# Adaptive-norm block: conv, attention and gated recurrence, then an MLP

A Trainium2 kernel in Tile, and a series of changes to it. Each change is traced through the code, then its result is given.

The kernel streams weight chunks through `run`, which loads each chunk on the sync queue. The adaptive-norm chunks go to the vector engine unsplit; the others are split into high and low float32r parts, which the job multiplies on the tensor engine into PSUM banks (`psg`, and `psd` for the down matrix). Four `xT` tiles are normalised and modulated into eight `hT` tiles, and the first projections are summed strip by strip into `acc0`. Convolution, attention and recurrence are Python generators in `side`, and `work` advances them by a cost budget after each job. Their outputs are projected, gated, merged and sent through `wo`, then through the up and down matrices, with `x2` parked in DRAM in between. The framework derives every wait from the tile accesses, and the large tiles share 27 slots of tag `s4`.

## The inputs

The reference program's inputs, by name, type and shape:

~~~text
x: float32 [1, 256, 2048]
c: float32 [1, 2048]
rel_bias: float32 [32, 12]
hgrn_lb_logits: float32 [1, 1024]
w_ada: float32 [1, 2048, 12288]
b_ada: float32 [1, 12288]
mix_norm_pre: float32 [1, 2048]
mix_norm_post: float32 [1, 2048]
w_in: float32 [1, 2048, 7936]
w_gate: float32 [1, 2048, 6144]
b_gate: float32 [1, 6144]
hgrn_norm_w: float32 [1, 128]
conv_w: float32 [1, 31, 768]
conv_b: float32 [1, 768]
conv_ln_g: float32 [1, 768]
conv_ln_b: float32 [1, 768]
w_a_out: float32 [1, 1024, 2048]
w_b_out: float32 [1, 256, 2048]
w_c_out: float32 [1, 768, 2048]
w_o: float32 [1, 2048, 2048]
mlp_norm_pre: float32 [1, 2048]
mlp_norm_post: float32 [1, 2048]
w_up: float32 [1, 2048, 8192]
w_down: float32 [1, 8192, 2048]
~~~

## The kernel

This version passes the check below.

~~~python
from contextlib import ExitStack
import numpy as np
import concourse.bass as bass
import concourse.tile as tile
from concourse import mybir
from concourse._compat import with_exitstack
F32 = mybir.dt.float32
F32R = mybir.dt.float32r
I32 = mybir.dt.int32
U8 = mybir.dt.uint8
AF = mybir.ActivationFunctionType
ALU = mybir.AluOpType
AX = mybir.AxisListType
PSUM = bass.MemoryType.PSUM
DRAM = bass.MemoryType.DRAM
P = 128
D = 2048
S = 256
KT = D // P
EPS = 1e-6
TINY = 1e-30
NEG = -1e30
U0 = 10
STRIPS = [[0], [1], [2, 3], [4, 5], [6, 7]]
VEC = {}
_o = 0
for _n, _w in (("c", 16), ("lb", 8), ("bsc1", 16), ("bsh1", 16), ("bsh2", 16), ("bsc2", 16),
               ("n1", 16), ("n2", 16), ("bg", 48), ("cw", 186), ("cb", 6), ("lng", 6), ("lnb", 6),
               ("hw", 1)):
    VEC[_n] = (_o, _o + _w)
    _o += _w
NVEC = _o
@with_exitstack
def hybrid_block(ctx: ExitStack, tc: tile.TileContext, a, out, dbg=None):
    nc = tc.nc
    dbg = dbg or {}
    cst = ctx.enter_context(tc.tile_pool(name="cst", bufs=1))
    s4p = ctx.enter_context(tc.tile_pool(name="s4p", bufs=1))
    wp = ctx.enter_context(tc.tile_pool(name="wp", bufs=1))
    sm = ctx.enter_context(tc.tile_pool(name="sm", bufs=1))
    dram = ctx.enter_context(tc.tile_pool(name="dram", bufs=1, space=DRAM))
    main_ps = ExitStack()
    psg = main_ps.enter_context(tc.tile_pool(name="psg", bufs=3, space=PSUM))
    psm = main_ps.enter_context(tc.tile_pool(name="psm", bufs=2, space=PSUM))
    cnt = [0]
    def nm(s):
        cnt[0] += 1
        return f"{s}_{cnt[0]}"
    NS4 = 27
    def s4(shape, dt=F32):
        return s4p.tile(shape, dt, tag="s4", name=nm("s4"), bufs=NS4)
    NS2 = 11
    def s2(shape, dt=F32):
        return sm.tile(shape, dt, tag="s2", name=nm("s2"), bufs=NS2)
    def small(shape, tag, bufs=2, dt=F32):
        return sm.tile(shape, dt, tag=tag, name=nm(tag), bufs=bufs)
    def bank():
        return psm.tile([P, 512], F32, tag="m", name=nm("m"))
    def dump(name, ap):
        if name in dbg:
            nc.sync.dma_start(dbg[name], ap)
    vec = cst.tile([P, NVEC], F32, name="vec")
    nc.sync.dma_start(vec, a["vec"])
    def V(n):
        lo, hi = VEC[n]
        return vec[:, lo:hi]
    ident = cst.tile([P, P], F32, name="ident")
    ones = cst.tile([P, P], F32, name="ones")
    masks = cst.tile([P, 7, 64], U8, name="masks")
    raw_n, hi_n, lo_n = 6, 6, 6
    def load(src, shape):
        t = wp.tile(shape, F32, tag="raw", name=nm("raw"), bufs=raw_n)
        nc.sync.dma_start(t, src.rearrange("p (a b) -> p a b", a=shape[1]))
        return t
    def split(raw, shape):
        h = wp.tile(shape, F32R, tag="hi", name=nm("hi"), bufs=hi_n)
        l = wp.tile(shape, F32R, tag="lo", name=nm("lo"), bufs=lo_n)
        nc.scalar.copy(h, raw)
        nc.vector.tensor_sub(l, raw, h.bitcast(F32))
        return h, l
    side = []
    def add_side(prio, gen):
        side.append((prio, len(side), gen))
        side.sort(key=lambda e: e[:2])
    def work(budget):
        while side and budget > 0:
            e = side[0]
            try:
                budget -= next(e[2])
            except StopIteration:
                side.remove(e)
    class Job:
        def __init__(self, src, shape, fn, ada=False, budget=1.3):
            self.src, self.shape, self.fn, self.ada, self.budget = src, shape, fn, ada, budget
            self.raw = self.hl = None
    def run(jobs, la=5, sa=3):
        n = len(jobs)
        for i in range(n + 0):
            for k in range(i, min(n, i + la + 1)):
                if jobs[k].raw is None:
                    jobs[k].raw = load(jobs[k].src, jobs[k].shape)
            for k in range(i, min(n, i + sa + 1)):
                if jobs[k].hl is None and not jobs[k].ada:
                    jobs[k].hl = split(jobs[k].raw, jobs[k].shape)
            j = jobs[i]
            if j.ada:
                j.fn(j.raw)
            else:
                j.fn(*j.hl)
            work(j.budget)
    def rsqrt(dst, src, scale, shape):
        if shape[1] > 8:
            v, y, t = s2(shape), s2(shape, I32), s2(shape)
        else:
            v, y, t = small(shape, "rv", bufs=1), small(shape, "ry", bufs=1, dt=I32), small(shape, "rt", bufs=1)
        nc.vector.tensor_scalar(v, src, scale, EPS, op0=ALU.mult, op1=ALU.add)
        nc.vector.tensor_scalar(y, v.bitcast(I32), 1, None, op0=ALU.logical_shift_right)
        nc.vector.tensor_scalar(y, y, -1.0, float(0x5F3759DF), op0=ALU.mult, op1=ALU.add)
        yf = y.bitcast(F32)
        for it in range(3):
            nc.vector.scalar_tensor_tensor(t, yf, -0.5, yf, op0=ALU.mult, op1=ALU.mult)
            nc.vector.tensor_mul(t, t, v)
            nc.vector.scalar_tensor_tensor(dst if it == 2 else yf, t, 1.5, yf, op0=ALU.add, op1=ALU.mult)
    def mm_a(ps, h, l, na, ah, al, first, last):
        for i in range(na):
            f, e = first and i == 0, last and i == na - 1
            for j in range(h.shape[2] // P):
                o = ps[:, j // 2, (j % 2) * S:(j % 2 + 1) * S]
                w = slice(j * P, (j + 1) * P)
                b0, b1 = j % 2 == 0, j % 2 == 1
                nc.tensor.matmul(o, h[:, i, w], ah[i], start=f and b0, stop=False, skip_group_check=True)
                nc.tensor.matmul(o, h[:, i, w], al[i], start=False, stop=False, skip_group_check=True)
                nc.tensor.matmul(o, l[:, i, w], ah[i], start=False, stop=e and b1, skip_group_check=True)
    def mm_b(ps, h, l, na, ah, al, first, last, tts=(0, 1)):
        n = h.shape[2]
        for i in range(na):
            f, e = first and i == 0, last and i == na - 1
            for t in tts:
                o = ps[:, t, :n]
                tk = slice(t * P, (t + 1) * P)
                nc.tensor.matmul(o, ah[i][:, tk], h[:, i, :], start=f, stop=False)
                nc.tensor.matmul(o, ah[i][:, tk], l[:, i, :], start=False, stop=False)
                nc.tensor.matmul(o, al[i][:, tk], h[:, i, :], start=False, stop=e)
    def ps_unit():
        return psg.tile([P, 2, 512], F32, tag="g", name=nm("g"))
    cact = cst.tile([P, 16], F32, name="cact")
    nc.scalar.activation(cact, V("c"), AF.Sigmoid)
    nc.vector.tensor_mul(cact, cact, V("c"))
    def ada_jobs(unit, finish, budget=0.0):
        st = {}
        def fn(raw, ch):
            if ch == 0:
                st["acc"] = s2([P, 512])
                nc.vector.tensor_scalar(st["acc"], raw[:, 0, :], cact[:, 0:1], None, op0=ALU.mult)
            else:
                nc.vector.scalar_tensor_tensor(st["acc"], raw[:, 0, :], cact[:, 2 * ch:2 * ch + 1], st["acc"],
                                               op0=ALU.mult, op1=ALU.add)
            nc.vector.scalar_tensor_tensor(st["acc"], raw[:, 1, :], cact[:, 2 * ch + 1:2 * ch + 2], st["acc"],
                                           op0=ALU.mult, op1=ALU.add)
            if ch == 7:
                finish(st["acc"])
        return [Job(a["wada"][unit * 8 + ch], [P, 2, 512], lambda r, ch=ch: fn(r, ch), ada=True, budget=budget)
                for ch in range(8)]
    def ada_cols(acc, kt, scale_col, shift_col, bsc, bsh, nw):
        ps = bank()
        for j in range(4):
            nc.tensor.matmul(ps[:, j:j + 1], acc[:, j * P:(j + 1) * P], ones[:, 0:1], start=True, stop=True)
        t = small([P, 2], "adat", bufs=2)
        nc.vector.tensor_add(t, ps[:, 0:2], V(bsc)[:, kt:kt + 2])
        nc.vector.scalar_tensor_tensor(scale_col[:, kt:kt + 2], t, 1.0, V(nw)[:, kt:kt + 2], op0=ALU.add, op1=ALU.mult)
        nc.vector.tensor_add(shift_col[:, kt:kt + 2], ps[:, 2:4], V(bsh)[:, kt:kt + 2])
    sc1 = cst.tile([P, 16], F32, name="sc1")
    sh1 = cst.tile([P, 16], F32, name="sh1")
    sc2 = cst.tile([P, 16], F32, name="sc2")
    sh2 = cst.tile([P, 16], F32, name="sh2")
    xT = []
    hT = []
    rbc = cst.tile([P, S], F32, name="rbc")
    def load_x():
        for q in range(4):
            t = s4([P, 4, S])
            nc.scalar.dma_start(t, a["xT"][:, q * 4:(q + 1) * 4, :])
            xT.append(t)
        ps = bank()
        for q in range(4):
            sq = s4([P, 4, S])
            nc.scalar.activation(sq, xT[q], AF.Square)
            for k in range(4):
                nc.tensor.matmul(ps[:, :S], ones, sq[:, k, :], start=q == 0 and k == 0, stop=q == 3 and k == 3)
        rsqrt(rbc, ps[:, :S], 1.0 / D, [P, S])
        for q in range(4):
            nc.vector.tensor_mul(xT[q], xT[q], rbc[:, None, :].to_broadcast([P, 4, S]))
    def make_h(acc, j):
        ada_cols(acc, 2 * j, sc1, sh1, "bsc1", "bsh1", "n1")
        t = s4([P, 2, 2, S], F32R)
        f = s2([P, 2, S])
        for i in range(2):
            kt = 2 * j + i
            nc.scalar.activation(f[:, i, :], xT[kt // 4][:, kt % 4, :], AF.Identity,
                                 scale=sc1[:, kt:kt + 1], bias=sh1[:, kt:kt + 1])
        nc.scalar.copy(t[:, 0], f)
        nc.vector.tensor_sub(t[:, 1], f, t[:, 0].bitcast(F32))
        hT.append(t)
    def h_hi(kt):
        return hT[kt // 2][:, 0, kt % 2, :]
    def h_lo(kt):
        return hT[kt // 2][:, 1, kt % 2, :]
    acc0 = [None] * U0
    pst = {}
    def start_job(u, s, ch, nch, kt0):
        last_strip = s == len(STRIPS) - 1
        def fn(h, l):
            if ch == 0:
                pst[u] = ps_unit()
            ps = pst[u]
            kts = [kt0 + 2 * ch, kt0 + 2 * ch + 1]
            mm_a(ps, h, l, 2, [h_hi(k) for k in kts], [h_lo(k) for k in kts], ch == 0, ch == nch - 1)
            if ch == nch - 1:
                if s == 0:
                    acc0[u] = s4([P, 4, S])
                    nc.scalar.copy(acc0[u].rearrange("p a b -> p (a b)"), ps.rearrange("p a b -> p (a b)"))
                else:
                    av = acc0[u].rearrange("p a b -> p (a b)")
                    nc.vector.tensor_add(av, ps.rearrange("p a b -> p (a b)"), av)
                if last_strip:
                    after_start(u)
        return Job(a["w1"][u * 8 + kt0 // 2 + ch], [P, 2, 512], fn, budget=1.3 if last_strip else 0.0)
    yv = [None] * 3
    ycT = [None] * 3
    def conv_gen(i):
        t = acc0[i]
        sg = s4([P, 2, S])
        nc.scalar.activation(sg, t[:, 2:4, :], AF.Sigmoid)
        u = s4([P, 2, S + 30])
        nc.vector.memset(u[:, :, 0:30], 0.0)
        nc.vector.tensor_mul(u[:, :, 30:], t[:, 0:2, :], sg)
        yield 0.8
        yv[i] = s4([P, 2, S])
        y = yv[i]
        for j in range(2):
            ct = 2 * i + j
            w = V("cw")[:, ct * 31:(ct + 1) * 31]
            nc.vector.tensor_scalar(y[:, j, :], u[:, j, 0:S], w[:, 0:1], V("cb")[:, ct:ct + 1],
                                    op0=ALU.mult, op1=ALU.add)
            for k in range(1, 31):
                nc.vector.scalar_tensor_tensor(y[:, j, :], u[:, j, k:k + S], w[:, k:k + 1], y[:, j, :],
                                               op0=ALU.mult, op1=ALU.add)
                yield 0.4
    def ln_gen():
        CW = 768
        ps = bank()
        for i in range(3):
            for j in range(2):
                nc.tensor.matmul(ps[:, :S], ones, yv[i][:, j, :], start=i + j == 0, stop=i == 2 and j == 1)
        mean = s2([P, S])
        nc.scalar.mul(mean, ps[:, :S], 1.0 / CW)
        yield 0.1
        ps2 = bank()
        for i in range(3):
            nc.vector.tensor_sub(yv[i], yv[i], mean[:, None, :].to_broadcast([P, 2, S]))
            sq = s4([P, 2, S])
            nc.scalar.activation(sq, yv[i], AF.Square)
            for j in range(2):
                nc.tensor.matmul(ps2[:, :S], ones, sq[:, j, :], start=i + j == 0, stop=i == 2 and j == 1)
            yield 0.6
        r = s2([P, S])
        rsqrt(r, ps2[:, :S], 1.0 / CW, [P, S])
        yield 4.0
        for i in range(3):
            y = yv[i]
            nc.vector.tensor_mul(y, y, r[:, None, :].to_broadcast([P, 2, S]))
            sg = s4([P, 2, S])
            for j in range(2):
                ct = 2 * i + j
                nc.scalar.activation(y[:, j, :], y[:, j, :], AF.Identity, scale=V("lng")[:, ct:ct + 1],
                                     bias=V("lnb")[:, ct:ct + 1])
            nc.scalar.activation(sg, y, AF.Sigmoid)
            yield 0.6
            nc.vector.tensor_mul(y, y, sg)
            t = s4([P, 2, 2, S], F32R)
            nc.scalar.copy(t[:, 0], y)
            nc.vector.tensor_sub(t[:, 1], y, t[:, 0].bitcast(F32))
            ycT[i] = t
            yield 1.2
        for i in range(3):
            dump(f"yc{i}", ycT[i][:, 0].bitcast(F32).rearrange("p a b -> p (a b)"))
    omlb = cst.tile([P, 8], F32, name="omlb")
    lbt = cst.tile([P, 8], F32, name="lbt")
    def lower_bounds():
        e = small([P, 8], "lbe", bufs=2)
        nc.vector.tensor_sub(e, V("lb"), V("lb"))
        nc.scalar.activation(e, e, AF.Exp)
        r = small([P, 8], "lbe", bufs=2)
        nc.vector.reciprocal(r, e)
        nc.vector.tensor_mul(e, e, r)
        nc.vector.tensor_sub(e, e, e)
        nc.vector.tensor_scalar(e, e, 0.0, None, op0=ALU.max)
        nc.vector.tensor_scalar(omlb, e, -1.0, 1.0, op0=ALU.mult, op1=ALU.add)
        nc.vector.tensor_scalar(lbt, e, TINY, None, op0=ALU.add)
    hg = {}
    def hgrn_prep(half):
        F = s4([P, 4, S])
        Q = s4([P, 4, S])
        K = s4([P, 4, S])
        hg[half] = [F, Q, K]
        for i in range(2):
            t = acc0[3 + 2 * half + i]
            z, qp = t[:, 0:2, :], t[:, 2:4, :]
            hs = slice(2 * i, 2 * i + 2)
            nc.scalar.activation(F[:, hs, :], z, AF.Sigmoid)
            nc.scalar.activation(K[:, hs, :], z, AF.Sigmoid, scale=-1.0)
            nc.scalar.activation(Q[:, hs, :], qp, AF.Sigmoid)
            for j in range(2):
                h = 4 * half + 2 * i + j
                nc.vector.tensor_scalar(F[:, 2 * i + j, :], F[:, 2 * i + j, :], omlb[:, h:h + 1], lbt[:, h:h + 1],
                                        op0=ALU.mult, op1=ALU.add)
                nc.vector.tensor_scalar(K[:, 2 * i + j, :], K[:, 2 * i + j, :], omlb[:, h:h + 1], None, op0=ALU.mult)
            yield 1.0
            nc.vector.tensor_mul(Q[:, hs, :], Q[:, hs, :], qp)
            yield 0.6
    vt = [None] * 6
    def vcol(c, n):
        u, o = divmod(c, 512)
        assert o + n <= 512
        return vt[u][:, :, o:o + n]
    yaT = [None] * 4
    def hgrn_levels(half):
        F, Q, K = hg[half]
        A = s4([P, 2, 4, P])
        for tl in range(2):
            ps = bank()
            for h in range(4):
                nc.tensor.matmul(ps[:, h * P:(h + 1) * P], K[:, h, tl * P:(tl + 1) * P], Q[:, h, tl * P:(tl + 1) * P],
                                 start=True, stop=True)
            nc.vector.tensor_mul(A[:, tl], ps.rearrange("p (h t) -> p h t", h=4),
                                 ident[:, None, :].to_broadcast([P, 4, P]))
            yield 0.6
        nc.vector.tensor_mul(Q, Q, F)
        yield 1.1
        TT = s4([P, 1024])
        T, toff = F, 0
        for lv in range(7):
            m = 1 << lv
            ps = bank()
            for tl in range(2):
                for h in range(4):
                    odd = Q[:, h, tl * P:(tl + 1) * P].rearrange("p (b two m) -> p b two m", two=2, m=m)[:, :, 1, :]
                    o = ps[:, (tl * 4 + h) * 64:(tl * 4 + h + 1) * 64].rearrange("p (b m) -> p b m", m=m)
                    nc.tensor.matmul(o, K[:, h, tl * P:(tl + 1) * P], odd, start=True, stop=True)
            Av = A.rearrange("p l h t -> p (l h) t").rearrange("p a (b two m) -> p a b two m", two=2, m=m)[:, :, :, 1, :]
            mk = masks[:, lv, None, :].to_broadcast([P, 8, 64]).rearrange("p a (b m) -> p a b m", m=m)
            nc.vector.copy_predicated(Av, mk, ps.rearrange("p (a b m) -> p a b m", a=8, m=m))
            yield 0.6
            nb = S // (2 * m)
            Qv = Q.rearrange("p h (b two m) -> p h b two m", two=2, m=m)
            Kv = K.rearrange("p h (b two m) -> p h b two m", two=2, m=m)
            Tv = T.rearrange("p h (b two) -> p h b two", two=2)
            te = Tv[:, :, :, 0:1].to_broadcast([P, 4, nb, m])
            to = Tv[:, :, :, 1:2].to_broadcast([P, 4, nb, m])
            nc.vector.tensor_mul(Qv[:, :, :, 1, :], Qv[:, :, :, 1, :], te)
            nc.vector.tensor_mul(Kv[:, :, :, 0, :], Kv[:, :, :, 0, :], to)
            yield 1.2
            if lv < 6:
                T2 = TT[:, toff:toff + 4 * nb].rearrange("p (h b) -> p h b", h=4)
                toff += 4 * nb
                nc.vector.tensor_mul(T2, Tv[:, :, :, 0], Tv[:, :, :, 1])
                T = T2
                yield 0.3
        A2 = s4([P, 4, P])
        ps = bank()
        for h in range(4):
            nc.tensor.matmul(ps[:, h * P:(h + 1) * P], K[:, h, 0:P], Q[:, h, P:S], start=True, stop=True)
        nc.scalar.copy(A2.rearrange("p h t -> p (h t)"), ps)
        yield 0.1
        O = s4([P, 2, 512])
        ss = small([P, 8], "hss", bufs=1)
        for tl in range(2):
            ps = bank()
            for h in range(4):
                v = vcol(768 + (4 * half + h) * P, P)
                o = ps[:, h * P:(h + 1) * P]
                nc.tensor.matmul(o, A[:, tl, h, :], v[:, tl, :], start=True, stop=tl == 0)
                if tl == 1:
                    nc.tensor.matmul(o, A2[:, h, :], v[:, 0, :], start=False, stop=True)
            nc.scalar.copy(O[:, tl, :], ps)
            jk = s2([P, P])
            for h in range(4):
                nc.scalar.activation(jk, O[:, tl, h * P:(h + 1) * P], AF.Square,
                                     accum_out=ss[:, tl * 4 + h:tl * 4 + h + 1])
            yield 0.1
        r = small([P, 8], "hr", bufs=1)
        rsqrt(r, ss, 1.0 / P, [P, 8])
        yield 1.0
        Ov = O.rearrange("p l (h v) -> p (l h) v", h=4)
        nc.vector.tensor_mul(Ov, Ov, r[:, :, None].to_broadcast([P, 8, P]))
        yield 1.1
        hg[half] = O
    def hgrn_out(half):
        O = hg[half]
        for i in range(2):
            g = vcol(1792 + (2 * half + i) * 256, 256)
            sg = s4([P, 2, 256])
            nc.scalar.activation(sg, g, AF.Sigmoid)
            nc.vector.tensor_mul(sg, sg, g)
            yield 0.6
            nc.vector.tensor_mul(O[:, :, i * 256:(i + 1) * 256], O[:, :, i * 256:(i + 1) * 256], sg)
            yield 0.6
            ps = bank()
            for h in range(2):
                for tl in range(2):
                    c = i * 256 + h * P
                    nc.tensor.transpose(ps[:, h * S + tl * P:h * S + (tl + 1) * P], O[:, tl, c:c + P], ident)
            t = s4([P, 2, 2, S], F32R)
            psv = ps.rearrange("p (h t) -> p h t", h=2)
            hw = V("hw")
            nc.scalar.activation(t[:, 0], psv, AF.Copy, scale=hw)
            nc.vector.scalar_tensor_tensor(t[:, 1], psv, hw, t[:, 0].bitcast(F32), op0=ALU.mult, op1=ALU.subtract)
            yaT[2 * half + i] = t
            dump(f"ya{2 * half + i}", t[:, 0].bitcast(F32).rearrange("p a b -> p (a b)"))
            yield 0.6
    bsc = dram.tile([12, 384], F32, name="bias_scratch")
    brep = dram.tile([12, P, 384], F32, name="bias_rows")
    def bias_repeat():
        for h in range(12):
            b0 = bsc[h:h + 1, :]
            nc.scalar.dma_start(brep[h], bass.AP(tensor=b0.tensor, offset=b0.offset, ap=[[0, P], [1, 384]]))
    def bias_rows():
        tb = s2([P, 3, 32])
        nc.gpsimd.memset(tb, 0.0)
        nc.gpsimd.memset(tb[32:33], NEG)
        for g in range(3):
            nc.scalar.dma_start(tb[0:32, g, 0:4], a["rel_bias"][:, 4 * g:4 * g + 4])
        for g in range(3):
            oh = s2([P, 384])
            nc.scalar.dma_start(oh, a["onehot"][:, g, :])
            ps = bank()
            nc.tensor.matmul(ps[0:32, 0:384], tb[:, g, :], oh, start=True, stop=True)
            br = s2([32, 384])
            nc.scalar.copy(br, ps[0:32, 0:384])
            nc.scalar.dma_start(bsc[4 * g:4 * g + 4, :], br[0:4, :])
    ybT = []
    yb = {}
    def attn_gen(slot):
        if slot == 0:
            yb["t"] = s4([P, 2, 256])
        bt = s4([P, 3, S])
        for g in range(3):
            b0 = brep[4 * g + slot]
            src = bass.AP(tensor=b0.tensor, offset=b0.offset + 127, ap=[[383, P], [1, S]])
            nc.scalar.dma_start(bt[:, g, :], src)
        pp = (slot % 2) * 64
        pr = slice(pp, pp + 64)
        jq, jk = slot // 2, 2 + slot // 2
        z = small([P, 2], "z", bufs=2)
        pso = bank()
        for tt in range(2):
            n = P * (tt + 1)
            L = s4([P, 3, n])
            gs = [(0, 1, 2)] if tt == 0 else [(0, 1), (2,)]
            for gg in gs:
                ps = bank()
                for x, g in enumerate(gg):
                    nc.tensor.matmul(ps[:, x * n:(x + 1) * n], acc0[7 + g][pr, jq, tt * P:(tt + 1) * P],
                                     acc0[7 + g][pr, jk, 0:n], start=True, stop=True)
                k = len(gg)
                nc.vector.scalar_tensor_tensor(L[:, gg[0]:gg[0] + k, :], ps[:, :k * n].rearrange("p (g s) -> p g s", g=k),
                                               0.125, bt[:, gg[0]:gg[0] + k, S - n:S], op0=ALU.mult, op1=ALU.add)
                yield 0.6
            mx = small([P, 1], "mx", bufs=2)
            nc.vector.tensor_reduce(mx, L.rearrange("p g s -> p (g s)"), axis=AX.X, op=ALU.max, negate=True)
            nc.scalar.activation(L, L, AF.Exp, bias=mx, accum_out=z[:, tt:tt + 1])
            yield 0.9
            nsb = tt + 1
            for g in range(3):
                if g == 0 or tt == 1 and g == 2:
                    pt_ps = bank()
                    pT = s4([P, 4, P])
                    q = 0
                for sb in range(nsb):
                    nc.tensor.transpose(pt_ps[:, q * P:(q + 1) * P], L[:, g, sb * P:(sb + 1) * P], ident)
                    q += 1
                if g == 2 or tt == 1 and g == 1:
                    nc.scalar.copy(pT[:, :q, :].rearrange("p a b -> p (a b)"), pt_ps[:, :q * P])
                    g0 = 0 if (tt == 0 or g == 1) else 2
                    for x in range(q):
                        gx, sb = g0 + x // nsb, x % nsb
                        v = vcol(gx * 256 + slot * 64, 64)
                        nc.tensor.matmul(pso[:, tt * 64:(tt + 1) * 64], pT[:, x, :], v[:, sb, :],
                                         start=gx == 0 and sb == 0, stop=gx == 2 and sb == nsb - 1)
                    yield 0.1
        rz = small([P, 2], "z", bufs=2)
        nc.vector.reciprocal(rz, z)
        for tt in range(2):
            nc.vector.tensor_scalar(yb["t"][:, tt, slot * 64:(slot + 1) * 64], pso[:, tt * 64:(tt + 1) * 64],
                                    rz[:, tt:tt + 1], None, op0=ALU.mult)
        yield 0.4
        if slot == 3:
            ps = bank()
            for j in range(2):
                for tt in range(2):
                    nc.tensor.transpose(ps[:, j * S + tt * P:j * S + (tt + 1) * P], yb["t"][:, tt, j * P:(j + 1) * P], ident)
            t = s4([P, 2, 2, S], F32R)
            psv = ps.rearrange("p (a b) -> p a b", a=2)
            nc.scalar.copy(t[:, 0], psv)
            nc.vector.tensor_sub(t[:, 1], psv, t[:, 0].bitcast(F32))
            ybT.append(t)
            dump("yb", t[:, 0].bitcast(F32).rearrange("p a b -> p (a b)"))
            yield 0.6
    def after_start(u):
        if u < 3:
            add_side(6 + u, conv_gen(u))
            if u == 2:
                add_side(9, ln_gen())
    nc.sync.dma_start(ones, a["ones"])
    first = ada_jobs(0, lambda acc: make_h(acc, 0))
    jobs = first
    load_x()
    lower_bounds()
    nc.scalar.dma_start(ident, a["ident"])
    mkf = s2([P, 7, 64])
    nc.scalar.dma_start(mkf, a["masks"])
    nc.gpsimd.tensor_copy(masks, mkf)
    bias_rows()
    kt0 = 0
    for s, st in enumerate(STRIPS):
        nch = len(st)
        gj = [start_job(u, s, ch, nch, kt0) for u in range(U0) for ch in range(nch)]
        aj = []
        if s + 1 < len(STRIPS):
            for j in STRIPS[s + 1]:
                aj += ada_jobs(j, lambda acc, j=j: make_h(acc, j))
        na, ng = len(aj), len(gj)
        ia = 0
        for ig, g in enumerate(gj):
            while ia < na and ia * ng <= ig * na:
                jobs.append(aj[ia])
                ia += 1
            jobs.append(g)
        jobs += aj[ia:]
        kt0 += 2 * nch
    def v_job(u, ch, half):
        nch = 4 if half else 8
        nk = 4 if half else 2
        def fn(h, l):
            if ch == 0:
                pst["v"] = ps_unit()
                if u == 0:
                    bias_repeat()
            kts = [ch * nk + i for i in range(nk)]
            mm_b(pst["v"], h, l, nk, [h_hi(k) for k in kts], [h_lo(k) for k in kts], ch == 0, ch == nch - 1)
            if ch == nch - 1:
                n = 256 if half else 512
                vt[u] = s4([P, 2, n])
                nc.scalar.copy(vt[u], pst["v"][:, :, :n])
                dump(f"v{u}", vt[u].rearrange("p a b -> p (a b)"))
                if u == 1:
                    for sl in range(4):
                        add_side(0, attn_gen(sl))
                if u == 2:
                    add_side(1, hgrn_prep(0))
                    add_side(2, hgrn_levels(0))
                if u == 4:
                    add_side(3, hgrn_out(0))
                    add_side(4, hgrn_prep(1))
                    add_side(4, hgrn_levels(1))
                if u == 5:
                    add_side(5, hgrn_out(1))
        return Job(a["wv"][u * 8 + ch], [P, nk, 256] if half else [P, 2, 512], fn)
    for u in range(5):
        jobs += [v_job(u, ch, False) for ch in range(8)]
    jobs += [v_job(5, ch, True) for ch in range(4)]
    gates = {}
    def gate_job(b, n, ch):
        def fn(h, l):
            if ch == 0:
                pst["gt"] = ps_unit()
            kts = [2 * ch, 2 * ch + 1]
            mm_a(pst["gt"], h, l, 2, [h_hi(k) for k in kts], [h_lo(k) for k in kts], ch == 0, ch == 7)
            if ch == 7:
                gates[b, n] = s4([P, 4, S])
                for j in range(4):
                    c = b * 16 + n * 4 + j
                    nc.scalar.activation(gates[b, n][:, j, :], pst["gt"][:, j // 2, (j % 2) * S:(j % 2 + 1) * S],
                                         AF.Sigmoid, bias=V("bg")[:, c:c + 1])
        return Job(a["wg"][(b * 4 + n) * 8 + ch], [P, 2, 512], fn)
    G1 = [None] * 4
    G2 = [None] * 4
    def g_finish(G, i, nw, off):
        def fin(acc):
            br = s2([1, 512])
            nc.scalar.dma_start(br, a["b_g"][off:off + 1, i * 512:(i + 1) * 512])
            nc.vector.tensor_add(acc[0:1, :], acc[0:1, :], br)
            ps = bank()
            nc.tensor.matmul(ps, ones, acc, start=True, stop=True)
            G[i] = s2([P, 512])
            nb = s2([P, 512])
            src = a[nw][0:1, i * 512:(i + 1) * 512]
            nc.scalar.dma_start(nb, bass.AP(tensor=src.tensor, offset=src.offset, ap=[[0, P], [1, 512]]))
            nc.vector.tensor_mul(G[i], ps, nb)
        return fin
    gj = [gate_job(b, n, ch) for n in range(4) for b in range(3) for ch in range(8)]
    merged = [None] * 4
    mhl = [None] * 4
    def act_of(ki):
        if ki < 4:
            return yaT[ki]
        if ki == 4:
            return ybT[0]
        return ycT[ki - 5]
    def proj_job(n, ki):
        b = 0 if ki < 4 else (1 if ki == 4 else 2)
        first, last = ki in (0, 4, 5), ki in (3, 4, 7)
        def fn(h, l):
            if first:
                pst["pj"] = ps_unit()
            t = act_of(ki)
            mm_a(pst["pj"], h, l, 2, [t[:, 0, 0, :], t[:, 0, 1, :]], [t[:, 1, 0, :], t[:, 1, 1, :]], first, last)
            if last:
                g = gates[b, n]
                gv = g.rearrange("p a b -> p (a b)")
                nc.vector.tensor_mul(gv, pst["pj"].rearrange("p a b -> p (a b)"), gv)
                if b == 0:
                    merged[n] = g
                else:
                    nc.vector.tensor_add(merged[n], merged[n], g)
                if b == 2:
                    mh = s4([P, 4, S], F32R)
                    ml = s4([P, 4, S], F32R)
                    nc.scalar.copy(mh, merged[n])
                    nc.vector.tensor_sub(ml, merged[n], mh.bitcast(F32))
                    mhl[n] = (mh, ml)
                    dump(f"mg{n}", merged[n].rearrange("p a b -> p (a b)"))
        return Job(a["wp"][n * 8 + ki], [P, 2, 512], fn)
    pj = [proj_job(n, ki) for n in range(4) for ki in range(8)]
    x2 = [None] * 4
    ss1 = cst.tile([P, 2, 4], F32, name="ss1")
    ss2 = cst.tile([P, 2, 4], F32, name="ss2")
    r1 = cst.tile([P, 2], F32, name="r1")
    r2 = cst.tile([P, 2], F32, name="r2")
    TAIL = 6
    def post_o(n, tts):
        ps = pst["o"]
        for t in tts:
            jk = s2([P, 512])
            nc.scalar.activation(jk, ps[:, t, :], AF.Square, accum_out=ss1[:, t, n:n + 1])
            nc.vector.tensor_mul(x2[n][:, t, :], ps[:, t, :], G1[n])
    h2 = []
    def make_h2(t):
        s = small([P, 1], "ssum", bufs=2)
        nc.vector.tensor_reduce(s, ss1[:, t, :], axis=AX.X, op=ALU.add)
        rsqrt(r1[:, t:t + 1], s, 1.0 / D, [P, 1])
        for n in range(4):
            nc.vector.scalar_tensor_tensor(x2[n][:, t, :], x2[n][:, t, :], r1[:, t:t + 1], xr[n][:, t, :],
                                           op0=ALU.mult, op1=ALU.add)
            jk = s2([P, 512])
            nc.scalar.activation(jk, x2[n][:, t, :], AF.Square, accum_out=ss2[:, t, n:n + 1])
        s = small([P, 1], "ssum", bufs=2)
        nc.vector.tensor_reduce(s, ss2[:, t, :], axis=AX.X, op=ALU.add)
        rsqrt(r2[:, t:t + 1], s, 1.0 / D, [P, 1])
        for n in range(4):
            xn = s2([P, 512])
            nc.vector.tensor_scalar(xn, x2[n][:, t, :], r2[:, t:t + 1], None, op0=ALU.mult)
            ps = bank()
            for k in range(4):
                nc.tensor.transpose(ps[:, k * P:(k + 1) * P], xn[:, k * P:(k + 1) * P], ident)
            f = s2([P, 4, P])
            for k in range(4):
                kt = 4 * n + k
                if k % 2:
                    nc.scalar.activation(f[:, k, :], ps[:, k * P:(k + 1) * P], AF.Identity,
                                         scale=sc2[:, kt:kt + 1], bias=sh2[:, kt:kt + 1])
                else:
                    nc.vector.tensor_scalar(f[:, k, :], ps[:, k * P:(k + 1) * P], sc2[:, kt:kt + 1], sh2[:, kt:kt + 1],
                                            op0=ALU.mult, op1=ALU.add)
            for q in range(2):
                if t == 0:
                    h2.append(s4([P, 2, 2, S], F32R))
                d = h2[2 * n + q]
                nc.scalar.copy(d[:, 0, :, t * P:(t + 1) * P], f[:, 2 * q:2 * q + 2, :])
                nc.vector.tensor_sub(d[:, 1, :, t * P:(t + 1) * P], f[:, 2 * q:2 * q + 2, :],
                                     d[:, 0, :, t * P:(t + 1) * P].bitcast(F32))
    xr = [None] * 4
    hold = []
    x2d = dram.tile([P, 2, D], F32, name="x2_scratch")
    def o_job(n, ch):
        def mm(h, l, c, tts):
            kts = [2 * c, 2 * c + 1]
            mm_b(pst["o"], h, l, 2, [mhl[k // 4][0][:, k % 4, :] for k in kts],
                 [mhl[k // 4][1][:, k % 4, :] for k in kts], c == 0, c == 7, tts)
        def fn(h, l):
            if ch == 0:
                pst["o"] = ps_unit()
                x2[n] = s4([P, 2, 512])
                xr[n] = s4([P, 2, 512])
                nc.scalar.dma_start(xr[n], a["x"][:, :, n * 512:(n + 1) * 512])
            if n < 3 or ch < 8 - TAIL:
                mm(h, l, ch, (0, 1))
                if ch == 7:
                    post_o(n, (0, 1))
                return
            hold.append((h, l, ch))
            if ch == 7:
                for t in range(2):
                    for hh, ll, c in hold:
                        mm(hh, ll, c, (t,))
                    post_o(n, (t,))
                    make_h2(t)
                for i in range(4):
                    nc.scalar.dma_start(x2d[:, :, i * 512:(i + 1) * 512], x2[i])
                for i in range(4):
                    dump(f"x2{i}", x2[i].rearrange("p a b -> p (a b)"))
        return Job(a["wo"][n * 8 + ch], [P, 2, 512], fn)
    oj = [o_job(n, ch) for n in range(4) for ch in range(8)]
    uT = [None] * 16
    def up_job(n, ch):
        def fn(h, l):
            if ch == 0:
                pst["u"] = ps_unit()
            t = h2[ch]
            mm_a(pst["u"], h, l, 2, [t[:, 0, 0, :], t[:, 0, 1, :]], [t[:, 1, 0, :], t[:, 1, 1, :]], ch == 0, ch == 7)
            if ch == 7:
                uT[n] = s4([P, 4, S])
                uv = uT[n].rearrange("p a b -> p (a b)")
                nc.scalar.activation(uv, pst["u"].rearrange("p a b -> p (a b)"), AF.Relu)
                nc.scalar.activation(uv, uv, AF.Square)
        return Job(a["wu"][n * 8 + ch], [P, 2, 512], fn)
    uj = [up_job(n, ch) for n in range(16) for ch in range(8)]
    g1_jobs = sum([ada_jobs(8 + i, g_finish(G1, i, "n_post1", 0)) for i in range(4)], [])
    m2_jobs = sum([ada_jobs(12 + i, lambda acc, i=i: ada_cols(acc, 2 * i, sc2, sh2, "bsc2", "bsh2", "n2"))
                   for i in range(8)], [])
    g2_jobs = sum([ada_jobs(20 + i, g_finish(G2, i, "n_post2", 1)) for i in range(4)], [])
    def weave(main, extra):
        res, ie = [], 0
        for i, m in enumerate(main):
            res.append(m)
            while ie < len(extra) and ie * len(main) < (i + 1) * len(extra):
                res.append(extra[ie])
                ie += 1
        return res + extra[ie:]
    jobs += gj[:32]
    jobs += weave(gj[32:72] + pj[:8] + gj[72:] + pj[8:] + oj[:-10], g1_jobs + m2_jobs)
    jobs += oj[-10:]
    jobs += weave(uj, g2_jobs)
    run(jobs)
    while side:
        work(10.0)
    main_ps.close()
    psd = ctx.enter_context(tc.tile_pool(name="psd", bufs=1, space=PSUM))
    pd = [psd.tile([P, 2, 512], F32, tag=f"d{n}", name=f"pd{n}") for n in range(4)]
    uhl = {}
    def get_u(q):
        if q < 16 and q not in uhl:
            uh = s4([P, 4, S], F32R)
            ul = s4([P, 4, S], F32R)
            nc.scalar.copy(uh, uT[q])
            nc.vector.tensor_sub(ul, uT[q], uh.bitcast(F32))
            uhl[q] = (uh, ul)
    ss3 = cst.tile([P, 2, 4], F32, name="ss3")
    r3 = cst.tile([P, 2], F32, name="r3")
    NT = 6
    x2b = [None] * 4
    held = []
    def post_d(t):
        ys = []
        for n in range(4):
            jk = s2([P, 512])
            nc.scalar.activation(jk, pd[n][:, t, :], AF.Square, accum_out=ss3[:, t, n:n + 1])
            y = s4([P, 512])
            nc.vector.tensor_mul(y, pd[n][:, t, :], G2[n])
            ys.append(y)
        s = small([P, 1], "ssum", bufs=2)
        nc.vector.tensor_reduce(s, ss3[:, t, :], axis=AX.X, op=ALU.add)
        rsqrt(r3[:, t:t + 1], s, 1.0 / D, [P, 1])
        for n in range(4):
            nc.vector.scalar_tensor_tensor(ys[n], ys[n], r3[:, t:t + 1], x2b[n][:, t, :], op0=ALU.mult, op1=ALU.add)
            nc.sync.dma_start(out[t * P:(t + 1) * P, n * 512:(n + 1) * 512], ys[n])
    def down_job(kt, hf):
        def mm(h, l, kt, hf, tts):
            uh, ul = uhl[kt // 4]
            for t in tts:
                tk = slice(t * P, (t + 1) * P)
                for i in range(2):
                    o = pd[2 * hf + i][:, t, :]
                    w = slice(i * 512, (i + 1) * 512)
                    nc.tensor.matmul(o, uh[:, kt % 4, tk], h[:, 0, w], start=kt == 0, stop=False)
                    nc.tensor.matmul(o, uh[:, kt % 4, tk], l[:, 0, w], start=False, stop=False)
                    nc.tensor.matmul(o, ul[:, kt % 4, tk], h[:, 0, w], start=False, stop=kt == 63)
        def fn(h, l):
            c = kt * 2 + hf
            if c % 8 == 0:
                get_u(c // 8)
            if c % 8 == 3:
                get_u(c // 8 + 1)
            if c in (80, 84, 88, 92):
                i = (c - 80) // 4
                x2b[i] = s4([P, 2, 512])
                nc.scalar.dma_start(x2b[i], x2d[:, :, i * 512:(i + 1) * 512])
            if c < 128 - NT:
                mm(h, l, kt, hf, (0, 1))
                return
            held.append((h, l, kt, hf))
            if c == 127:
                for t in range(2):
                    for hh, ll, k, f in held:
                        mm(hh, ll, k, f, (t,))
                    post_d(t)
        return Job(a["wd"][kt * 2 + hf], [P, 1, 1024], fn)
    run([down_job(kt, hf) for kt in range(64) for hf in range(2)])
def _t5_bucket(dist):
    exact = 16
    d = np.maximum(dist, 1).astype(np.float32)
    large = exact + (np.log(d / np.float32(exact)) / np.float32(np.log(2048 / exact))
                     * np.float32(32 - exact)).astype(np.int32)
    return np.where(dist < exact, dist, np.clip(large, exact, 31))
def _constants():
    onehot = np.zeros((P, 3, 384), np.float32)
    for g, (window, dil) in enumerate(((128, 1), (512, 4), (2048, 16))):
        for j in range(384):
            d = 383 - j - 128
            ok = d >= 0 and d % dil == 0 and d // dil <= window // dil
            onehot[int(_t5_bucket(np.array(d))) if ok else 32, g, j] = 1.0
    masks = np.zeros((P, 7, 64), np.float32)
    for lv in range(7):
        m = 1 << lv
        for c in range(64):
            b = c // m
            masks[2 * b * m:(2 * b + 1) * m, lv, c] = 1
    return {"onehot": onehot, "masks": masks, "ident": np.eye(P, dtype=np.float32),
            "ones": np.ones((P, P), np.float32)}
def _chunks(w, kt=2, cols=512):
    K, N = w.shape
    return np.ascontiguousarray(
        w.reshape(K // (kt * P), kt, P, N // cols, cols).transpose(3, 0, 2, 1, 4)).reshape(-1, P, kt * cols)
def _cols(v, n):
    return np.ascontiguousarray(v.reshape(n, P).T)
def layout(inputs):
    i = {k: np.asarray(v) for k, v in inputs.items()}
    cat = np.concatenate
    a = dict(_constants())
    x = i["x"][0]
    a["x"] = np.ascontiguousarray(x.reshape(2, P, D).transpose(1, 0, 2))
    a["xT"] = np.ascontiguousarray(x.T.reshape(KT, P, S).transpose(1, 0, 2))
    a["rel_bias"] = np.ascontiguousarray(i["rel_bias"])
    w = i["w_in"][0]
    sp = np.cumsum([0, 1024, 1024, 1024, 1024, 768, 768, 768, 768, 768])
    aq, af, ai, ag, bq, bk, bv, ca, cg = (w[:, sp[k]:sp[k + 1]] for k in range(9))
    blk = lambda m, k: m[:, k * 256:(k + 1) * 256]
    w1 = []
    for k in range(3):
        w1 += [blk(ca, k), blk(cg, k)]
    for k in range(4):
        w1 += [blk(af, k), blk(aq, k)]
    for k in range(3):
        w1 += [blk(bq, k), blk(bk, k)]
    a["w1"] = _chunks(cat(w1, 1))
    wv = cat([bv, ai, ag], 1)
    a["wv"] = cat([_chunks(wv[:, :2560]), _chunks(wv[:, 2560:], 4, 256)], 0)
    a["wg"] = _chunks(i["w_gate"][0])
    pr = cat([i["w_a_out"][0], i["w_b_out"][0], i["w_c_out"][0]], 0)
    a["wp"] = _chunks(pr)
    a["wo"] = _chunks(i["w_o"][0])
    a["wu"] = _chunks(i["w_up"][0])
    a["wd"] = np.ascontiguousarray(i["w_down"][0].reshape(64, P, 2, 1024).transpose(0, 2, 1, 3)).reshape(128, P, 1024)
    m = i["w_ada"][0]
    sh1, sc1, g1, sh2, sc2, g2 = (m[:, k * D:(k + 1) * D] for k in range(6))
    ad = []
    for k in range(8):
        ad += [blk(sc1, k), blk(sh1, k)]
    ad.append(g1)
    for k in range(8):
        ad += [blk(sc2, k), blk(sh2, k)]
    ad.append(g2)
    a["wada"] = _chunks(cat(ad, 1))
    b = i["b_ada"][0].reshape(6, D)
    a["b_g"] = np.ascontiguousarray(b[[2, 5]])
    a["n_post1"] = i["mix_norm_post"]
    a["n_post2"] = i["mlp_norm_post"]
    cw = i["conv_w"][0].T.reshape(6, P, 31).transpose(1, 0, 2).reshape(P, 186)
    a["vec"] = np.ascontiguousarray(cat([
        _cols(i["c"], 16), _cols(i["hgrn_lb_logits"], 8), _cols(b[1], 16), _cols(b[0], 16), _cols(b[3], 16),
        _cols(b[4], 16), _cols(i["mix_norm_pre"], 16), _cols(i["mlp_norm_pre"], 16), _cols(i["b_gate"], 48), cw,
        _cols(i["conv_b"], 6), _cols(i["conv_ln_g"], 6), _cols(i["conv_ln_b"], 6), _cols(i["hgrn_norm_w"], 1)], 1))
    return a
def kernel(**inputs):
    import concourse.bacc as bacc
    from concourse.bass_utils import run_bass_kernel_spmd
    arrays = layout(inputs)
    nc = bacc.Bacc("TRN2", target_bir_lowering=False, num_devices=1)
    aps = {k: nc.dram_tensor(k, v.shape, mybir.dt.from_np(v.dtype), kind="ExternalInput").ap() for k, v in arrays.items()}
    out = nc.dram_tensor("out", (S, D), F32, kind="ExternalOutput").ap()
    with tile.TileContext(nc) as tc:
        hybrid_block(tc, aps, out)
    r = run_bass_kernel_spmd(nc, [arrays], core_ids=[0])
    return r.results[0]["out"].reshape(1, S, D)
~~~

## The check

Each version is built for the chip and then run in the instruction-level simulator with its race detector on. The run must end, and the outputs must be finite and agree with the reference within bounds. A version can fail by a data race (a PSUM bank conflict among them), a semaphore race, a deadlock, NaN or inf, wrong values, a read of memory that it has not written, or a refusal by the build. The simulator fills memory that was never written with NaN and refuses most reads of bytes that still belong to an earlier tile. Tile gives a tile its slot at its first write; tiles of one tag take their slots in the order in which the code first writes them, while other ready work may be reordered; a deadlock over slots is found when the kernel is built.

## Change 1, to the kernel above

~~~diff
--- before.py
+++ after.py
@@ -517,9 +517,7 @@
     load_x()
     lower_bounds()
     nc.scalar.dma_start(ident, a["ident"])
-    mkf = s2([P, 7, 64])
-    nc.scalar.dma_start(mkf, a["masks"])
-    nc.gpsimd.tensor_copy(masks, mkf)
+    nc.scalar.dma_start(masks, a["masks"])
     bias_rows()
     kt0 = 0
     for s, st in enumerate(STRIPS):
@@ -758,7 +756,6 @@
     ss3 = cst.tile([P, 2, 4], F32, name="ss3")
     r3 = cst.tile([P, 2], F32, name="r3")
     NT = 6
-    x2b = [None] * 4
     held = []
     def post_d(t):
         ys = []
@@ -772,7 +769,7 @@
         nc.vector.tensor_reduce(s, ss3[:, t, :], axis=AX.X, op=ALU.add)
         rsqrt(r3[:, t:t + 1], s, 1.0 / D, [P, 1])
         for n in range(4):
-            nc.vector.scalar_tensor_tensor(ys[n], ys[n], r3[:, t:t + 1], x2b[n][:, t, :], op0=ALU.mult, op1=ALU.add)
+            nc.vector.scalar_tensor_tensor(ys[n], ys[n], r3[:, t:t + 1], x2[n][:, t, :], op0=ALU.mult, op1=ALU.add)
             nc.sync.dma_start(out[t * P:(t + 1) * P, n * 512:(n + 1) * 512], ys[n])
     def down_job(kt, hf):
         def mm(h, l, kt, hf, tts):
@@ -791,10 +788,6 @@
                 get_u(c // 8)
             if c % 8 == 3:
                 get_u(c // 8 + 1)
-            if c in (80, 84, 88, 92):
-                i = (c - 80) // 4
-                x2b[i] = s4([P, 2, 512])
-                nc.scalar.dma_start(x2b[i], x2d[:, :, i * 512:(i + 1) * 512])
             if c < 128 - NT:
                 mm(h, l, kt, hf, (0, 1))
                 return
@@ -819,7 +812,7 @@
             d = 383 - j - 128
             ok = d >= 0 and d % dil == 0 and d // dil <= window // dil
             onehot[int(_t5_bucket(np.array(d))) if ok else 32, g, j] = 1.0
-    masks = np.zeros((P, 7, 64), np.float32)
+    masks = np.zeros((P, 7, 64), np.uint8)
     for lv in range(7):
         m = 1 << lv
         for c in range(64):
@@ -856,7 +849,7 @@
     wv = cat([bv, ai, ag], 1)
     a["wv"] = cat([_chunks(wv[:, :2560]), _chunks(wv[:, 2560:], 4, 256)], 0)
     a["wg"] = _chunks(i["w_gate"][0])
-    pr = cat([i["w_a_out"][0], i["w_b_out"][0], i["w_c_out"][0]], 0)
+    pr = cat([i["w_c_out"][0], i["w_b_out"][0], i["w_a_out"][0]], 0)
     a["wp"] = _chunks(pr)
     a["wo"] = _chunks(i["w_o"][0])
     a["wu"] = _chunks(i["w_up"][0])
~~~

The change loads masks as uint8 in one DMA, reads x2 in post_d in place of the reloaded x2b, and stacks wp as w_c_out, w_b_out, w_a_out. Two things are to be checked: whether the 27 s4 slots suffice with x2 live until post_d, and whether each wp chunk that proj_job loads belongs to the activation that act_of(ki) returns.

Four `x2` tiles now live until `post_d`. In the up phase they stand beside 8 `h2` tiles and the `uT` written so far. When `up_job(15, 0)` begins, 15 + 8 + 4 = 27 slots are taken. The last readers of `h2` are the matmuls of `up_job(15, ch)`, which precede the first write of `uT[15]`, so slots come free for it. The down phase holds at most 23, at `c % 8 == 3` with c = 3. `x2` is not rewritten after `make_h2`, so `post_d` adds what `x2d` carried, and the 27 slots suffice. The masks array and tile are both uint8.

`_chunks(pr)` puts rows 256·ki to 256·ki + 255 of column block n at index `n * 8 + ki`. The new stack has `w_c_out` in rows 0–767, `w_b_out` in 768–1023 and `w_a_out` from 1024.

`act_of(ki)` still returns `yaT[ki]` for ki 0–3, `ybT[0]` for 4 and `ycT[ki - 5]` for 5–7. So `yaT` meets `w_c_out` and `w_b_out`, while `ybT` and `ycT` meet `w_a_out`. The shapes agree and nothing stops the build, but every projection pairs the wrong operands, and the output is finite and wrong.

Verdict: it gives wrong values.

Result: the version gave wrong values.

~~~text
output 0 (1, 256, 2048): relative error 1.045e+00 (under 2e-2 is asked for); farthest at (0, 132, 1961): -8.580680847167969 for 8.942739486694336
~~~

## Change 2, to the kernel above

~~~diff
--- before.py
+++ after.py
@@ -508,18 +508,20 @@
             yield 0.6
     def after_start(u):
         if u < 3:
-            add_side(6 + u, conv_gen(u))
+            side.append(conv_gen(u))
             if u == 2:
-                add_side(9, ln_gen())
+                side.append(ln_gen())
+        elif u == 4:
+            side.append(hgrn_prep(0))
+        elif u == 6:
+            side.append(hgrn_prep(1))
     nc.sync.dma_start(ones, a["ones"])
     first = ada_jobs(0, lambda acc: make_h(acc, 0))
     jobs = first
     load_x()
     lower_bounds()
     nc.scalar.dma_start(ident, a["ident"])
-    mkf = s2([P, 7, 64])
-    nc.scalar.dma_start(mkf, a["masks"])
-    nc.gpsimd.tensor_copy(masks, mkf)
+    nc.scalar.dma_start(masks, a["masks"])
     bias_rows()
     kt0 = 0
     for s, st in enumerate(STRIPS):
~~~

The change appends generators to side directly in after_start, adds hgrn_prep calls there, and loads masks by one nc.scalar.dma_start. Two things are to be checked: whether every entry of side has the form that work and the sort in add_side index, and whether a["masks"] and the masks tile have dtypes that a DMA on that queue may join.

`add_side` stores `(prio, len(side), gen)`, and `work` takes `e = side[0]` and calls `next(e[2])`. The new `side.append(conv_gen(u))` stores a bare generator, which cannot be indexed, so the `work(j.budget)` that follows unit 0's last chunk would raise a TypeError. This is a real fault, but `after_start` is called only from the jobs of `start_job`, and these execute only inside `run(jobs)`.

Earlier in the body, before `run(jobs)`, stands `nc.scalar.dma_start(masks, a["masks"])`. The destination is `cst.tile([P, 7, 64], U8, name="masks")`. The source comes from `masks = np.zeros((P, 7, 64), np.float32)`, which the diff leaves alone, and `kernel` declares its DRAM tensor with `mybir.dt.from_np(v.dtype)`, hence float32.

The transfer would therefore turn 4-byte floats into 1-byte integers. The Trainium skill's page "DMA: Bandwidth & Descriptors" states that a cast during a DMA needs the GpSimd queue, and that this is enforced when the kernel is built; `nc.scalar` is a hardware-descriptor queue. The build refuses this line before any job is traced, so the fault in `side` is never reached.

Verdict: the build refuses it.

Result: the version was refused by the build.

~~~text
ValueError: only gpsimd can initiate dmas that cast (dtypes that differ, or float32r to float32r), but attempted to cast in_=AP(tensor=DRamTensorHandle(name='masks', shape=VecI64([128, 7, 64]), dtype=dt.float32, base_partition=0, manual_sbuf_range=None, manual_base_name=None, donated_from=None), offset=0, ap=[[448, 128], [64, 7], [1, 64]], const_val=None, runtime_checks=(), dep_tracking_offset=None) to out=AP(tensor=Tile(name='masks_79', shape=VecI64([128, 7, 64]), dtype=dt.uint8, base_partition=0, manual_sbuf_range=None, manual_base_name=None, donated_from=None), offset=0, ap=[[448, 128], [64, 7], [1, 64]], const_val=None, runtime_checks=(), dep_tracking_offset=None)
  line 894, in kernel: hybrid_block(tc, aps, out)
  line 524, in hybrid_block: nc.scalar.dma_start(masks, a["masks"])
~~~

## Change 3, to the kernel above

~~~diff
--- before.py
+++ after.py
@@ -444,9 +444,9 @@
         if slot == 0:
             yb["t"] = s4([P, 2, 256])
         bt = s4([P, 3, S])
+        b0 = bsc[slot:slot + 1, :]
         for g in range(3):
-            b0 = brep[4 * g + slot]
-            src = bass.AP(tensor=b0.tensor, offset=b0.offset + 127, ap=[[383, P], [1, S]])
+            src = bass.AP(tensor=b0.tensor, offset=b0.offset + 4 * g * 384 + 127, ap=[[-1, P], [1, S]])
             nc.scalar.dma_start(bt[:, g, :], src)
         pp = (slot % 2) * 64
         pr = slice(pp, pp + 64)
@@ -517,9 +517,7 @@
     load_x()
     lower_bounds()
     nc.scalar.dma_start(ident, a["ident"])
-    mkf = s2([P, 7, 64])
-    nc.scalar.dma_start(mkf, a["masks"])
-    nc.gpsimd.tensor_copy(masks, mkf)
+    nc.scalar.dma_start(masks, a["masks"])
     bias_rows()
     kt0 = 0
     for s, st in enumerate(STRIPS):
@@ -544,8 +542,6 @@
         def fn(h, l):
             if ch == 0:
                 pst["v"] = ps_unit()
-                if u == 0:
-                    bias_repeat()
             kts = [ch * nk + i for i in range(nk)]
             mm_b(pst["v"], h, l, nk, [h_hi(k) for k in kts], [h_lo(k) for k in kts], ch == 0, ch == nch - 1)
             if ch == nch - 1:
@@ -819,7 +815,7 @@
             d = 383 - j - 128
             ok = d >= 0 and d % dil == 0 and d // dil <= window // dil
             onehot[int(_t5_bucket(np.array(d))) if ok else 32, g, j] = 1.0
-    masks = np.zeros((P, 7, 64), np.float32)
+    masks = np.zeros((P, 7, 64), np.uint8)
     for lv in range(7):
         m = 1 << lv
         for c in range(64):
~~~

The change makes attn_gen read bt straight from bsc with a partition step of -1, drops the bias_repeat call, and loads masks as uint8. Two things are to be checked: whether the access pattern is accepted and gives bt the elements that brep gave, and whether each such read is ordered after the writes of bsc in bias_rows.

`brep[h]` holds 128 copies of row h of `bsc`, 384 elements apart, so a step of 383 from element 127 reads column 127 − p + s for partition p. The new source starts at element 127 of row `4 * g + slot` and steps by −1, which also reads column 127 − p + s. The columns run from 0 to 382 inside a row of 384, so the elements are the same.

The pattern itself is `ap=[[-1, P], [1, S]]`. Its dim 0 pairs with the 128 partitions of `bt[:, g, :]`, and it walks backwards through DRAM. The compiler takes a backward step on the DRAM side only in a dim after the first; the old `[[383, P], [1, S]]` went forward in both.

`bias_rows` writes `bsc` in three DMAs traced before `run(jobs)`. The new read keeps `b0.tensor`, so the framework sees a read after those writes and waits for them. The masks array and tile are both uint8. Ordering and values are in order, but the DMA into `bt` cannot be compiled, and the build refuses the kernel.

Verdict: the build refuses it.

Result: the version was refused by the build.

~~~text
ValueError: I-3554: neuron-cc cannot compile the DMA traced at kernel.py:450. Its source access pattern on bias_scratch_90 is [[-1, 128], [1, 256]] ([step, count] in elements, after Bass reshaped it to match the other side), starting at element 127. Dim 0 has a step of -1, and only a later dim may step backwards through DRAM. Issue one DMA for each step of dim 0, or copy in forward order and reorder afterwards (a matmul with a flipped identity reverses the partitions of finite values).
  line 889, in kernel: r = run_bass_kernel_spmd(nc, [arrays], core_ids=[0])
~~~

## Change 4, to the kernel above

~~~diff
--- before.py
+++ after.py
@@ -517,9 +517,7 @@
     load_x()
     lower_bounds()
     nc.scalar.dma_start(ident, a["ident"])
-    mkf = s2([P, 7, 64])
-    nc.scalar.dma_start(mkf, a["masks"])
-    nc.gpsimd.tensor_copy(masks, mkf)
+    nc.scalar.dma_start(masks, a["masks"])
     bias_rows()
     kt0 = 0
     for s, st in enumerate(STRIPS):
@@ -602,14 +600,14 @@
     merged = [None] * 4
     mhl = [None] * 4
     def act_of(ki):
-        if ki < 4:
-            return yaT[ki]
-        if ki == 4:
+        if ki < 3:
+            return ycT[ki]
+        if ki == 3:
             return ybT[0]
-        return ycT[ki - 5]
+        return yaT[ki - 4]
     def proj_job(n, ki):
-        b = 0 if ki < 4 else (1 if ki == 4 else 2)
-        first, last = ki in (0, 4, 5), ki in (3, 4, 7)
+        b = 2 if ki < 3 else (1 if ki == 3 else 0)
+        first, last = ki in (0, 3, 4), ki in (2, 3, 7)
         def fn(h, l):
             if first:
                 pst["pj"] = ps_unit()
@@ -619,11 +617,11 @@
                 g = gates[b, n]
                 gv = g.rearrange("p a b -> p (a b)")
                 nc.vector.tensor_mul(gv, pst["pj"].rearrange("p a b -> p (a b)"), gv)
-                if b == 0:
+                if b == 2:
                     merged[n] = g
                 else:
                     nc.vector.tensor_add(merged[n], merged[n], g)
-                if b == 2:
+                if b == 0:
                     mh = s4([P, 4, S], F32R)
                     ml = s4([P, 4, S], F32R)
                     nc.scalar.copy(mh, merged[n])
@@ -819,7 +817,7 @@
             d = 383 - j - 128
             ok = d >= 0 and d % dil == 0 and d // dil <= window // dil
             onehot[int(_t5_bucket(np.array(d))) if ok else 32, g, j] = 1.0
-    masks = np.zeros((P, 7, 64), np.float32)
+    masks = np.zeros((P, 7, 64), np.uint8)
     for lv in range(7):
         m = 1 << lv
         for c in range(64):
~~~

The change reorders the projections to ycT, ybT, yaT in act_of and proj_job, and loads masks as uint8 in one DMA. Two things are to be checked: whether ycT is filled by ln_gen before the first proj_job reads it, and whether chunk ki of a["wp"] holds the weight rows that match act_of(ki).

`ycT[i]` is set in `ln_gen`, which with the convolutions has the lowest priority in `side`. The yields of all generators add up to 155.3: 74.4 for convolution, 11.3 for `ln_gen`, 17.8 for attention and 51.8 for the recurrence. Before the first `proj_job` come 19 jobs of the last strip with work queued, 44 `v_job` and 72 gate jobs. Each spends at least 1.3 while work remains, and 135 × 1.3 = 175.5, so `ycT` is filled in time.

`pr` still stacks `w_a_out`, `w_b_out`, `w_c_out`, and `a["wp"][n * 8 + ki]` holds its rows 256·ki to 256·ki + 255. Chunks 0–3 are therefore `w_a_out`, chunk 4 is `w_b_out`, and chunks 5–7 are `w_c_out`.

The new `act_of` returns `ycT[ki]` for ki 0–2, `ybT[0]` for 3 and `yaT[ki - 4]` for 4–7. So `ycT` and `ybT` are multiplied by `w_a_out`, `yaT[0]` by `w_b_out`, and `yaT[1]` to `yaT[3]` by `w_c_out`. The uint8 masks match their tile, and the gates follow `b` correctly, but every product uses another branch's weights and the output is wrong.

Verdict: it gives wrong values.

Result: the version gave wrong values.

~~~text
output 0 (1, 256, 2048): relative error 1.048e+00 (under 2e-2 is asked for); farthest at (0, 90, 1838): 13.309463500976562 for -7.120945930480957
~~~
